# A change to a kernel

A Trainium2 kernel in raw Bass. Each change is traced through the code before it is run; then its result is given, and at the end why.

## The inputs

From the reference program:

~~~python
D_MODEL = 1024
BATCH = 1
SEQ = 512
DEPTH = 1
CHUNK = 64
Q_BLOCK = 128
N_HEADS = 8
QK_NOPE_DIM = 64
QK_ROPE_DIM = 32
V_HEAD_DIM = 64
Q_LORA_RANK = 512
KV_LORA_RANK = 256
MLA_WIDTH = N_HEADS * V_HEAD_DIM
ROPE_THETA = 10000.0
POOL_WINDOWS = (2, 4, 8, 16)
N_POOL_GROUPS = len(POOL_WINDOWS)
POOL_WIDTH = D_MODEL // 2
POOL_GROUP_DIM = POOL_WIDTH // N_POOL_GROUPS
MIX_WIDTH = MLA_WIDTH + POOL_WIDTH
IN_COLS = Q_LORA_RANK + KV_LORA_RANK + QK_ROPE_DIM + POOL_WIDTH
D_FF = 2816
LN_EPS = 1e-5
RMS_EPS = 1e-6
N_SUBLAYERS = 3
ALPHA = (2.0 * DEPTH) ** 0.25
BETA = (8.0 * DEPTH) ** -0.25
kernel_name = "hybrid_mla_multiscale_pool_macaron_deepnorm_adaln"
_drawn_inputs = setup_inputs
def setup_inputs(seed: int = 0) -> dict:
    key = jax.random.key(seed)
    ks = jax.random.split(key, 24)
    f32 = jnp.float32
    def nrm(k, shape, scale):
        return jax.random.normal(k, shape, f32) * scale
    x = jax.random.normal(ks[0], (BATCH, SEQ, D_MODEL), f32)
    c = jax.random.normal(ks[1], (BATCH, D_MODEL), f32)
    offsets = jax.random.randint(ks[2], (BATCH, 1), 0, 1024, dtype=jnp.int32)
    positions = offsets + jnp.arange(SEQ, dtype=jnp.int32)[None, :]
    return {
        'x': x,
        'c': c,
        'positions': positions,
        'ln_in_g': 1.0 + nrm(ks[3], (D_MODEL,), 0.02),
        'ln_in_b': nrm(ks[4], (D_MODEL,), 0.02),
        'w_ada': nrm(ks[5], (DEPTH, D_MODEL, N_SUBLAYERS * 3 * D_MODEL), 0.5 * D_MODEL ** -0.5),
        'b_ada': nrm(ks[6], (DEPTH, N_SUBLAYERS * 3 * D_MODEL), 0.02),
        'ffn1_w_in': nrm(ks[7], (DEPTH, D_MODEL, 2 * D_FF), D_MODEL ** -0.5),
        'ffn1_w_out': nrm(ks[8], (DEPTH, D_FF, D_MODEL), BETA * D_FF ** -0.5),
        'w_in': nrm(ks[9], (DEPTH, D_MODEL, IN_COLS), D_MODEL ** -0.5),
        'q_norm_g': 1.0 + nrm(ks[10], (DEPTH, Q_LORA_RANK), 0.02),
        'kv_norm_g': 1.0 + nrm(ks[11], (DEPTH, KV_LORA_RANK), 0.02),
        'w_uq': nrm(ks[12], (DEPTH, Q_LORA_RANK, N_HEADS * (QK_NOPE_DIM + QK_ROPE_DIM)), Q_LORA_RANK ** -0.5),
        'w_ukv': nrm(ks[13], (DEPTH, KV_LORA_RANK, N_HEADS * (QK_NOPE_DIM + V_HEAD_DIM)), KV_LORA_RANK ** -0.5),
        'pool_w': nrm(ks[14], (DEPTH, N_POOL_GROUPS, POOL_GROUP_DIM, POOL_GROUP_DIM), POOL_GROUP_DIM ** -0.5),
        'pool_b': nrm(ks[15], (DEPTH, N_POOL_GROUPS, POOL_GROUP_DIM), 0.02),
        'pool_scale': 1.0 + nrm(ks[16], (DEPTH, POOL_WIDTH), 0.02),
        'w_out': nrm(ks[17], (DEPTH, MIX_WIDTH, D_MODEL), BETA * MIX_WIDTH ** -0.5),
        'ffn2_w_in': nrm(ks[18], (DEPTH, D_MODEL, 2 * D_FF), D_MODEL ** -0.5),
        'ffn2_w_out': nrm(ks[19], (DEPTH, D_FF, D_MODEL), BETA * D_FF ** -0.5),
        'post_ln_g': 1.0 + nrm(ks[20], (DEPTH, N_SUBLAYERS, D_MODEL), 0.02),
        'post_ln_b': nrm(ks[21], (DEPTH, N_SUBLAYERS, D_MODEL), 0.02),
    }
def setup_inputs(seed=0):
    import zlib
    import numpy as np
    out = dict(_drawn_inputs(seed))
    spreads = {}
    factors = {'ln_in_g': 3.003,
     'ln_in_b': 2.864,
     'b_ada': 5.94,
     'q_norm_g': 8.0,
     'kv_norm_g': 8.0,
     'w_uq': 5.049,
     'pool_b': 8.0,
     'pool_scale': 8.0}
    for name, (base, spread) in spreads.items():
        noise = np.random.default_rng([zlib.crc32(name.encode()), seed]).standard_normal(out[name].shape)
        drawn = base * np.exp(spread * noise) if base else spread * noise
        out[name] = __import__('jax').numpy.asarray(drawn.astype(out[name].dtype))
    for name, factor in factors.items():
        out[name] = (out[name] * factor).astype(out[name].dtype)
    return out
~~~

## The kernel

This version passes the check below. Parts that the changes do not touch are left out, as marked.

~~~python
import math
from contextlib import ExitStack
import numpy as np
import concourse.bass as bass
from concourse import mybir
P = 128
TOK = 512
D = 1024
KD = D // P
D_FF = 2816
FT = D_FF // P
HEADS, NOPE, ROPE, VDIM = 8, 64, 32, 64
QR, KVR = 512, 256
KQ, KKV = QR // P, KVR // P
# ... lines 15 to 18 left out
QB = TOK // P
ALPHA = 2.0 ** 0.25
LN_EPS, RMS_EPS = 1e-5, 1e-6
SM_SCALE = (NOPE + ROPE) ** -0.5
# ... lines 23 to 28 stand in the diff
DOWN = DPM * KD
N_PROJ = 2 + 1 + KQ + NPG
MIX = N_PROJ + 1 + 1 + HEADS // 2 + KD
F1 = 0
F1_DOWN = F1 + UP
MX = F1_DOWN + DOWN
U_KNOPE = MX + N_PROJ
U_V = U_KNOPE + 1
U_UQ = U_V + 1
# ... lines 38 to 42 left out
C_LNG = 0
C_LNB = C_LNG + 4 * KD
C_BADA = C_LNB + 4 * KD
# ... lines 46 to 50 left out
C_SIGN = C_FREQ + 1
C_RCNT = C_SIGN + 1
C_ID = C_RCNT + PADW
COLS = C_ID + P
ADA = 9 * KD
ADA_FIRST = 2 * KD
RING_TILES = ADA - ADA_FIRST
# ... lines 58 to 74 left out
    return (r - two_pi if 2 * r > two_pi else r) / one
TWO_PI_PARTS = _parts(2.0 * math.pi, (12, 12, 0))
PI12_PARTS = _parts(_mod_two_pi(12), (12, 0))
# ... lines 78 to 89 stand in the diff
    with ExitStack() as ctx:
        def sb(name, shape, dt=F32, where=ctx):
            return where.enter_context(nc.sbuf_tensor(name, shape, dt))
        def sem(name):
            return ctx.enter_context(nc.semaphore(name))
        cols = sb("cols", [P, COLS])
        mod = sb("mod", [P, ADA])
        modb = sb("modb", [P, ADA])
# ... lines 98 to 101 left out
        h_hi = sb("h_hi", [P, KD, TOK], F32R)
        h_lo = sb("h_lo", [P, KD, TOK], F32R)
        x = sb("x", [P, KD, TOK])
        w_hi = sb("w_hi", [P, SLOTS, UNIT], F32R)
        w_lo = sb("w_lo", [P, SLOTS, UNIT], F32R)
        raw = sb("raw", [P, SLOTS, UNIT])
        act_t = sb("act_t", [P, 2, TOK])
        s_sum = sb("s_sum", [P, TOK])
        q_sum = sb("q_sum", [P, TOK])
        sq = sb("sq", [P, 2, TOK])
        var = sb("var", [P, TOK])
        y0 = sb("y0", [P, TOK])
        tmp = sb("tmp", [P, TOK])
        rstd = sb("rstd", [P, TOK])
        shift = sb("shift", [P, TOK])
        scale1 = sb("scale1", [P, 3, KD])
        G = sb("G", [P, 3, KD])
        B0 = scale1
        B = sb("B", [P, 3, KD])
        gate = sb("gate", [P, 3, KD])
        ag = sb("ag", [P, 3, KD])
# ... lines 123 to 132 stand in the diff
        c_act = sb("c_act", [P, D], F32, ffn_ctx)
        ada_ring = sb("ada_ring", [P, 2, D], F32, ffn_ctx)
        ffn_ctx.close()
        mix_ctx = ExitStack()
        cqn_hi = sb("cqn_hi", [P, KQ, TOK], F32R, mix_ctx)
        cqn_lo = sb("cqn_lo", [P, KQ, TOK], F32R, mix_ctx)
# ... lines 139 to 158 left out
        PT = [pt_even[:, :, :], u[:, :, PADW:PADW + TOK]]
        kr = V[:, 1, :]
        rope_t = tmp
        pos_i = V[:, 0, :].bitcast(I32)
        ang, turns, k1, k2, r1, r2, r3 = (Q[:, j, :] for j in range(7))
        bank = [ctx.enter_context(nc.psum_tensor(f"bank{b}", [P, TOK], F32)) for b in range(8)]
# ... lines 165 to 172 stand in the diff
        s_cact = sem("c_act_ready")
        s_ones, s_pad = sem("ones_ready"), sem("pad_ready")
        s_hi, s_lo = sem("w_hi_done"), sem("w_lo_done")
# ... lines 176 to 181 stand in the diff
        s_cc = [sem(f"shift_copied{p}") for p in range(4)]
        s_xs = [sem(f"x_shifted{p}") for p in range(4)]
        s_acc = [sem(f"sums_done{p}") for p in range(4)]
        s_st = [sem(f"stats_done{p}") for p in range(4)]
# ... lines 186 to 188 left out
        s_hf = [sem(f"h_full{p}") for p in range(4)]
        s_hh = [sem(f"h_hi_done{p}") for p in range(4)]
        s_hl = [sem(f"h_lo_done{p}") for p in range(4)]
        s_res = [sem(f"residual_scaled{p}") for p in range(4)]
        s_silu = [sem(f"silu_done{f}") for f in range(2)]
        s_prod = [sem(f"product_done{f}") for f in range(2)]
# ... lines 195 to 216 left out
        T_Q = T_V + QB
# ... lines 218 to 226 left out
        def group_ready(eng, t):
            if t < T_V:
                at = (s_grp, t - T_KN + 1) if t < T_V - 1 else (s_used, U_KNOPE + 1)
            elif t < T_Q:
                at = (s_grp, t - T_V + 4) if t < T_Q - 1 else (s_used, U_V + 1)
            elif t < T_PL:
                hd = t - T_Q
                at = (s_used, U_UQ + hd // 2 + 1) if hd % 2 else (s_grp, 7 + hd // 2)
# ... lines 235 to 240 stand in the diff
                yield (k, k if k < n else None, k - 1 if 0 <= k - 1 < n else None,
                       k - 3 if 0 <= k - 3 < n else None,
                       (k - 4) // QB if (k - 4) % QB == QB - 1 and 0 <= k - 4 < n else None,
# ... lines 244 to 253 stand in the diff
                if n >= SLOTS:
                    sp.wait_ge(s_lo, n - SLOTS + 1)
                sp.dma_start(raw[:, slot, 0:width], wunits[n][:, 0:width]).then_inc(s_raw[slot], 16)
            def ada(a):
# ... lines 258 to 275 stand in the diff
            sp.dma_start(pos_i, pos_rows).then_inc(s_pos, 16)
            for n in range(MX + SLOTS + LEAD, UNITS):
                unit(n)
            for m in range(KD):
                sp.wait_ge(s_hh[3], m + 1)
                sp.dma_start(outT[m], x[:, m, :]).then_inc(s_out, 16)
            sp.wait_ge(s_out, 16 * KD)
        @block.tensor
        def _(pe):
            mm = nc.tensor.matmul
            def mm3(out, lhs, rhs, first, last):
                (lh, ll), (rh, rl) = lhs, rhs
# ... lines 288 to 295 stand in the diff
                for j in range(3):
                    pe.wait_ge(s_lo, base + j + 1)
# ... lines 298 to 323 stand in the diff
            def stats_begin(p):
                pe.wait_ge(s_acc[p], 2 * (KD - 2))
                mm(bank[MEAN][:], ones_d[:], s_sum[:], start=True, stop=False)
                mm(bank[SQR][:], ones_d[:], q_sum[:], start=True, stop=False)
            def stats_end(p):
                pe.wait_ge(s_e[p], KD)
                mm(bank[MEAN][:], ones_d[:], x[:, KD - 1, :], start=False, stop=True).then_inc(s_st[p], 1)
                pe.wait_ge(s_sq[p], KD)
                mm(bank[SQR][:], ones_d[:], sq[:, (KD - 1) % 2, :], start=False, stop=True)\
                    .then_inc(s_st[p], 1)
            def down_tile(base, per, p, rhs, k_last, m, ready):
                y = bank[Y0 + m % 2][:]
                for j in range(per):
                    n = base + per * m + j
                    pe.wait_ge(s_lo, n + 1)
                    if j == 0 and m >= 2:
                        pe.wait_ge(s_e[p], m - 1)
                    for kk in range(k_last if j == per - 1 else KD):
                        k = KD * j + kk
                        if m == 0 and ready(k) is not None:
                            pe.wait_ge(*ready(k))
                        if m == 1 and k == (4 if per == 1 else KD):
# ... lines 346 to 352 stand in the diff
                for m in range(KD):
# ... lines 354 to 378 stand in the diff
                pe.wait_ge(s_lo, MX + t + 1)
                if t >= 4:
                    emptied(pe, t - 4)
                whole_unit(MX + t, bank[t % 4][:])
                if t == 4:
                    pe.wait_ge(s_msum, 1)
                    mm(bank[MEAN][:], ones_t[:], s_sum[:], start=True, stop=True).then_inc(s_mst, 1)
                if t == 7:
                    pe.wait_ge(s_msum, KQ)
                    mm(bank[SQR][:], ones_t[:], q_sum[:], start=True, stop=True).then_inc(s_mst, 1)
            pe.wait_ge(s_lo, U_KNOPE + 1)
            pe.wait_ge(s_ll, KKV)
            for j in range(HEADS // 2):
# ... lines 392 to 398 stand in the diff
            for j in range(QB):
# ... lines 400 to 409 stand in the diff
                t = T_Q + hd
                pe.wait_ge(s_lo, U_UQ + hd // 2 + 1)
# ... lines 412 to 418 stand in the diff
            for g in range(NPG):
                t = T_PL + g
                emptied(pe, t - 4)
                pe.wait_ge(s_win, POOLED[g])
                mm(bank[t % 4][:], poolw[:, g * P:(g + 1) * P], u[:, g, PADW:], start=True, stop=True)\
# ... lines 424 to 426 left out
            for step, k, _, kt, hv, _ in attn_steps():
                if k is not None:
                    hd, i = divmod(k, QB)
                    pe.wait_ge(s_q, hd + 1)
                    if k >= 3:
                        pe.wait_ge(s_exp, k - 2)
                    mm(bank[4 + k % 3][:, 0:(i + 1) * P], Q[0:NOPE + ROPE, hd, i * P:(i + 1) * P],
                       K[0:NOPE + ROPE, hd, 0:(i + 1) * P], start=True, stop=True).then_inc(s_s, 1)
                if kt is not None:
                    hd, i = divmod(kt, QB)
# ... lines 437 to 442 left out
                    for j in range(i + 1):
                        last = nc.tensor.transpose(out[:, j * P:(j + 1) * P],
                                                   prob[:, kt % 3, j * P:(j + 1) * P], ident)
                    last.then_inc(s_t, 1)
                if hv is not None:
                    pe.wait_ge(s_te, QB * (hv + 1))
# ... lines 449 to 451 left out
                    for j in range(QB):
                        last = mm(bank[hv // 2 % 2][r0:r0 + VDIM, j * P:],
                                  V[:, j, hv * VDIM:(hv + 1) * VDIM], PT[hv % 2][:, j, j * P:],
                                  start=j == 0, stop=j == QB - 1)
                    last.then_inc(s_pv, 1)
            down(U_OUT, 1, 2, h, KD,
                 lambda k: {0: (s_ml, HEADS), HEADS // 2: (s_pl, NPG)}.get(k))
            ffn(F2, 1, 2, a_hi2, a_lo2)
# ... lines 460 to 474 stand in the diff
            def root(p, mean_at):
                act.wait_ge(s_st[p], mean_at)
                fn(tmp[:], bank[MEAN][:], ACT.Square).then_inc(s_rq[p], 1)
                act.wait_ge(s_rv[p], 1)
                fn(y0[:], var[:], ACT.Ln).then_inc(s_rq[p], 1)
                act.wait_ge(s_rq[p], 2)
                fn(y0[:], y0[:], ACT.Exp, scale=-0.5).then_inc(s_rq[p], 1)
# ... lines 482 to 484 left out
            def h_split(p):
                for m in range(KD):
                    act.wait_ge(s_hf[p], m + 1)
                    fn(h_hi[:, m, :], act_t[:, m % 2, :], ACT.Copy).then_inc(s_hh[p], 1)
            def square(p, m):
                if m == 0:
                    return
                if m == 1:
                    act.wait_ge(s_xs[p], 1)
                    fn(q_sum[:], x[:, 0, :], ACT.Square).then_inc(s_sq[p], 1)
                act.wait_ge(s_e[p], m + 1)
                if m >= 3:
                    act.wait_ge(s_acc[p], 2 * (m - 2))
# ... lines 498 to 505 stand in the diff
                    if t < FT:
# ... lines 507 to 514 stand in the diff
                    for j in range(DPM):
                        n = base + UP + DPM * m + j + LEAD
                        if j == DPM - 1 and m < KD - 1:
                            square(p, m)
                        if n < UNITS:
                            act_hi(act, n)
                preload(2 + f, ACT.Ln)
                square(p, KD - 1)
                root(p, 1)
# ... lines 524 to 539 stand in the diff
                act.wait_ge(s_used, MX + t + 1)
                fn(dst, bank[t % 4][:], ACT.Copy)
                fn(sq_dst, bank[t % 4][:], ACT.Square).then_inc(s_eva, 1)
                act_hi(act, MX + t + LEAD)
            def rms_root(which):
                act.wait_ge(s_mv, 4 * which + 1)
                fn(y0[:], var[:], ACT.Ln).then_inc(s_ma, 1)
                act.wait_ge(s_ma, 2 * which + 1)
                fn(y0[:], y0[:], ACT.Exp, scale=-0.5).then_inc(s_ma, 1)
# ... lines 549 to 578 left out
            fn(rope_t[64:96, :], rope_t[64:96, :], ACT.Sin, scale=-1.0,
               bias=halfpi[64:96, :]).then_inc(s_ropet, 1)
            fn(rope_t[96:128, :], r1[96:128, :], ACT.Sin,
               scale=cols[96:128, C_SIGN:C_SIGN + 1]).then_inc(s_ropet, 1)
# ... lines 583 to 600 left out
            for step, k, _, kt, _, hm in attn_steps():
                if k is not None:
# ... lines 603 to 606 left out
                    fn(prob[:, k % 3, 0:(i + 1) * P], bank[4 + k % 3][:, 0:(i + 1) * P], ACT.Exp,
                       bias=nmax[:, k:k + 1], accum_out=psums[:, k:k + 1]).then_inc(s_exp, 1)
                if kt is not None:
                    hd, i = divmod(kt, QB)
# ... lines 611 to 616 left out
                if hm is not None:
                    act.wait_ge(s_pv, hm + 1)
                    r0 = VDIM * (hm % 2)
                    fn(h_hi[r0:r0 + VDIM, hm // 2, :], bank[hm // 2 % 2][r0:r0 + VDIM, :],
                       ACT.Copy).then_inc(s_mh, 1)
# ... lines 622 to 630 left out
            for m in range(KD):
                act.wait_ge(s_nx[3], 2 * m + 2)
                fn(x[:, m, :], x[:, m, :], ACT.Identity, scale=cols[:, C_LNG + 3 * KD + m:C_LNG + 3 * KD + m + 1],
                   bias=cols[:, C_LNB + 3 * KD + m:C_LNB + 3 * KD + m + 1]).then_inc(s_hh[3], 1)
        @block.vector
# ... lines 636 to 642 stand in the diff
                    dve.wait_ge(s_adadone, prev_done)
                stt(junk, slot_ap, 1.0, c_act[:], MUL, MUL, accum_out=mod[:, t:t + 1])\
                    .then_inc(s_adadone, 1)
            def ada_ring_tile(a):
                ada(ada_ring[:, a % 2, :], (s_ada[a % 2], 16 * (a // 2 + 1)), ADA_FIRST + a, ADA_FIRST + a)
            ncol = [0]
            def col(ins):
# ... lines 650 to 656 left out
            def derive_in(s):
                sh, sc = 3 * KD * s, 3 * KD * s + KD
                add_bias(sh, sh + 2 * KD)
                col(ts(scale1[:, s, :], modb[:, sc:sc + KD], 1.0, None, ADD))
                col(tt(G[:, s, :], scale1[:, s, :], c8(C_LNG + s * KD), MUL))
                col(tt(B0[:, s, :], scale1[:, s, :], c8(C_LNB + s * KD), MUL))
                col(tt(B[:, s, :], B0[:, s, :], modb[:, sh:sh + KD], ADD))
                col(ts(ag[:, s, :], c8(C_LNG + s * KD), ALPHA, None, MUL))
                col(ts(ab[:, s, :], c8(C_LNB + s * KD), ALPHA, None, MUL))
# ... lines 666 to 669 left out
            def root(p, both_at):
                dve.wait_ge(s_st[p], both_at)
                dve.wait_ge(s_rq[p], 1)
                stt(var[:], bank[SQR][:], LN_EPS, tmp[:], ADD, SUB).then_inc(s_rv[p], 1)
                dve.wait_ge(s_rq[p], 3)
                tt(tmp[:], y0[:], y0[:], MUL).then_inc(s_rv[p], 1)
                dve.wait_ge(s_rv[p], 2)
                stt(tmp[:], tmp[:], -0.5, var[:], MUL, MUL).then_inc(s_rv[p], 1)
                dve.wait_ge(s_rv[p], 3)
                stt(rstd[:], tmp[:], 1.5, y0[:], ADD, MUL).then_inc(s_rv[p], 1)
                dve.wait_ge(s_rv[p], 4)
                stt(shift[:], bank[MEAN][:], -1.0, rstd[:], MUL, MUL).then_inc(s_rv[p], 1)
            def h_full(p, m):
                dve.wait_ge(s_nx[p], 2 * m + 2)
                if m >= 2:
                    dve.wait_ge(s_hl[p], m - 1)
                ts(act_t[:, m % 2, :], x[:, m, :], G[:, p, m:m + 1], B[:, p, m:m + 1], MUL, ADD)\
                    .then_inc(s_hf[p], 1)
            def normalise(p, h_too=True):
                dve.wait_ge(s_rv[p], 4)
                def a(m):
                    tt(x[:, m, :], x[:, m, :], rstd[:], MUL).then_inc(s_nx[p], 1)
                def b(m):
                    if m == 0:
                        dve.wait_ge(s_rv[p], 5)
                    dve.wait_ge(s_nx[p], 2 * m + 1)
                    tt(x[:, m, :], x[:, m, :], shift[:], ADD).then_inc(s_nx[p], 1)
                a(0)
                for m in range(KD):
                    b(m)
                    if m + 1 < KD:
                        a(m + 1)
                    if h_too:
# ... lines 703 to 709 stand in the diff
                    cp(shift[:], bank[MEAN][:]).then_inc(s_cc[p], 1)
                if m >= 1:
                    dve.wait_ge(s_xs[p], m + 1)
                stt(x[:, m, :], bank[Y0 + m % 2][:], gate[:, p - 1, m:m + 1], x[:, m, :], MUL, ADD)\
                    .then_inc(s_e[p], 1)
# ... lines 715 to 727 stand in the diff
                            product(base, f, t - 1)
                if f == 0:
                    dve.wait_ge(s_adadone, ADA_FIRST + 2 * FT)
                    derive_gate(0)
                    derive_in(1)
                    derive_gate(1)
                for m in range(KD):
# ... lines 735 to 743 left out
                    if f == 0 and m == KD - 3:
                        dve.wait_ge(s_adadone, ADA)
                        derive_in(2)
                        derive_gate(2)
# ... lines 748 to 777 stand in the diff
            def rms_newton(which, src, scale):
                dve.wait_ge(s_mst, which + 1)
                b = 4 * which
                ts(var[:], src, scale, RMS_EPS, MUL, ADD).then_inc(s_mv, 1)
                dve.wait_ge(s_ma, 2 * which + 2)
                tt(tmp[:], y0[:], y0[:], MUL).then_inc(s_mv, 1)
                dve.wait_ge(s_mv, b + 2)
                stt(tmp[:], tmp[:], -0.5, var[:], MUL, MUL).then_inc(s_mv, 1)
                dve.wait_ge(s_mv, b + 3)
                stt(rstd[:], tmp[:], 1.5, y0[:], ADD, MUL).then_inc(s_mv, 1)
                dve.wait_ge(s_mv, b + 4)
            def u_out(g):
                dve.wait_ge(s_used, MX + 3 + KQ + g + 1)
                cp(u[:, g, PADW:], bank[(3 + KQ + g) % 4][:]).then_inc(s_evd, 1)
# ... lines 792 to 886 left out
            for step, k, kn, _, _, hm in attn_steps():
# ... lines 888 to 895 left out
                if kn is not None:
# ... lines 897 to 901 left out
                    ts(pr, pr, pinv[:, kn:kn + 1], None, MUL).then_inc(s_p, 1)
                if hm is not None:
                    dve.wait_ge(s_mh, hm + 1)
                    r0 = VDIM * (hm % 2)
                    tt(h_lo[r0:r0 + VDIM, hm // 2, :], bank[hm // 2 % 2][r0:r0 + VDIM, :],
                       h_hi[r0:r0 + VDIM, hm // 2, :].bitcast(F32), SUB).then_inc(s_ml, 1)
# ... lines 908 to 910 left out
            root(2, 2)
            normalise(2)
            ffn(F2, 1, 3)
# ... lines 914 to 924 stand in the diff
            def a_split(f, a_hi, a_lo, t):
                pool.wait_ge(s_ah[f], t + 1)
                tt(a_lo[:, t, :], act_t[:, t % 2, :], a_hi[:, t, :].bitcast(F32), SUB)\
# ... lines 928 to 934 stand in the diff
                    pool.wait_ge(s_e[p], m + 1)
                    if m == 1:
                        pool.wait_ge(s_xs[p], 1)
                        tt(s_sum[:], x[:, 0, :], x[:, 1, :], ADD).then_inc(s_acc[p], 1)
                    else:
                        pool.wait_ge(s_acc[p], 2 * m - 2)
                        tt(s_sum[:], s_sum[:], x[:, m, :], ADD).then_inc(s_acc[p], 1)
                    pool.wait_ge(s_sq[p], m + 1)
                    tt(q_sum[:], q_sum[:], sq[:, m % 2, :], ADD).then_inc(s_acc[p], 1)
            def ffn(f, p, a_hi, a_lo):
                for t in range(FT):
                    a_split(f, a_hi, a_lo, t)
                sums(p)
# ... lines 948 to 954 stand in the diff
            nc.gpsimd.memset(u[:, :, 0:PADW], 0.0).then_inc(s_pad, 1)
            pool.wait_ge(s_eva, 2)
            tt(s_sum[:], s_sum[:], sq[:, 0, :], ADD).then_inc(s_msum, 1)
            pool.wait_ge(s_eva, 4)
            tt(q_sum[:], q_sum[:], sq[:, 1, :], ADD).then_inc(s_msum, 1)
# ... lines 960 to 963 left out
            for j in (2, 3):
                pool.wait_ge(s_eva, 3 + j)
                pool.wait_ge(s_msum, j)
                tt(q_sum[:], q_sum[:], sq[:, j % 2, :], ADD).then_inc(s_msum, 1)
# ... lines 968 to 1002 left out
def kernel(**inputs):
# ... lines 1004 to 1010 left out
    for base, w_in, w_out in ((F1, "ffn1_w_in", "ffn1_w_out"), (F2, "ffn2_w_in", "ffn2_w_out")):
# ... lines 1012 to 1038 left out
        np.tile(1.0 / np.arange(1, PADW + 1), (P, 1)), np.eye(P)], 1).astype(np.float32)
    cols = np.concatenate([
        by_tile(a["ln_in_g"]), by_tile(a["post_ln_g"][0]), by_tile(a["ln_in_b"]),
# ... lines 1042 to 1048 stand in the diff
        "pos_rows": np.broadcast_to(a["positions"][0], (P, TOK)),
        "cols_in": cols,
        "pool_w": a["pool_w"][0].transpose(1, 0, 2).reshape(P, NPG * P),
# ... lines 1052 to 1056 left out
    args.append(nc.dram_tensor("outT", (KD, P, TOK), mybir.dt.float32, kind="ExternalOutput").ap())
# ... lines 1058 to 1060 left out
~~~

## The check

Each version is built for the chip and then run in the instruction-level simulator with its race detector on. The run must end, and the outputs must be finite and agree with the reference within bounds. A version can fail by a data race, a semaphore race, a deadlock, NaN or inf, wrong values, a read of memory that it has not written, or a refusal by the build. The simulator fills memory that was never written with NaN and refuses most reads of bytes that still belong to an earlier tile.

## Change 1, to the kernel above

~~~diff
--- before.py
+++ after.py
@@ -23,6 +23,8 @@
 MASKED = -3.0e38
 SLOTS = 4
 LEAD = 3
+EARLY = 6
+FIRST_RING = 12
 UNIT = KD * P
 UP = 2 * FT
 DPM = 3
@@ -78,12 +80,28 @@
 PI22_PARTS = _parts(_mod_two_pi(22), (12, 0))
 PI_CLAMP = 3.1415925
 ROPE_STEPS = 2 + 2 + 1 + 2 + 1 + 4 * (2 + len(TWO_PI_PARTS)) + 4 + 2 + 1
+def w_slot(n):
+    return n if n < EARLY else (n - EARLY) % SLOTS
+def w_before(n):
+    if n < EARLY:
+        return 0
+    return n - EARLY + 1 if n < EARLY + SLOTS else n - SLOTS + 1
+def split_next(base, i):
+    if base != F1:
+        return base + i + LEAD
+    if i < SLOTS:
+        return EARLY + i
+    return i + LEAD if i + LEAD >= EARLY + SLOTS else None
+def up_bank(f, t):
+    if f == 0:
+        return 2 * t if t < EARLY // 2 else 2 * ((t - EARLY // 2) % 2)
+    return 2 * (t % 2)
 def unit_width(n):
     for down, end in ((F1_DOWN, MX), (F2_DOWN, UNITS)):
         if down <= n < end and (n - down) % DPM == DPM - 1:
             return LAST_K * P
     return UNIT
-def build(nc, xT, wunits, ada_w, c_rows, pos_rows, cols_dram, pool_w, outT):
+def build(nc, x_rows, wunits, ada_w, c_rows, pos_rows, cols_dram, pool_w, outT):
     F32, F32R, BF16, I32 = (mybir.dt.float32, mybir.dt.float32r, mybir.dt.bfloat16, mybir.dt.int32)
     ALU, ACT, AX = mybir.AluOpType, mybir.ActivationFunctionType, mybir.AxisListType
     ADD, SUB, MUL = ALU.add, ALU.subtract, ALU.mult
@@ -123,10 +141,24 @@
         ab = sb("ab", [P, 3, KD])
         ones_t = sb("ones_t", [P, P])
         ones_d = sb("ones_d", [P, P])
-        margin = sb("margin", [P, 80])
+        margin = sb("margin", [P, 16])
         ident = cols[:, C_ID:C_ID + P]
+        def parts(n, lo, hi):
+            if SLOTS <= n < EARLY:
+                return w_hi_early[:, n - SLOTS, lo:hi], w_lo_early[:, n - SLOTS, lo:hi]
+            return w_hi[:, w_slot(n), lo:hi], w_lo[:, w_slot(n), lo:hi]
         with ExitStack() as start:
-            ada_first = sb("ada_first", [P, ADA_FIRST, D], F32, start)
+            ada_first = sb("ada_first", [P, FIRST_RING, D], F32, start)
+            x_tok = sb("x_tok", [P, QB, D], F32, start)
+            w_hi_early = sb("w_hi_early", [P, EARLY - SLOTS, UNIT], F32R, start)
+            w_lo_early = sb("w_lo_early", [P, EARLY - SLOTS, UNIT], F32R, start)
+            bn6 = sb("bn6", [P, QB, 2, 6], F32, start)
+            meanvar = sb("meanvar", [P, QB, 2], F32, start)
+            tvar = sb("tvar", [P, QB], F32, start)
+            ty0 = sb("ty0", [P, QB], F32, start)
+            ttmp = sb("ttmp", [P, QB], F32, start)
+            trstd = sb("trstd", [P, QB], F32, start)
+            tshift = sb("tshift", [P, QB], F32, start)
         ffn_ctx = ExitStack()
         a_hi1 = sb("a_hi1", [P, FT, TOK], F32R, ffn_ctx)
         a_lo1 = sb("a_lo1", [P, FT, TOK], F32R, ffn_ctx)
@@ -165,8 +197,8 @@
         Y0, MEAN, SQR = 4, 6, 7
         s_cols, s_pos = sem("cols_loaded"), sem("pos_loaded")
         s_c, s_poolw = sem("c_loaded"), sem("poolw_loaded")
-        s_x = [sem(f"x_loaded{i}") for i in range(2)]
-        s_ada1 = [sem(f"ada_first_loaded{i}") for i in range(4)]
+        s_x = [sem(f"x_loaded{i}") for i in range(QB)]
+        s_ada1 = [sem(f"ada_first_loaded{i}") for i in range(FIRST_RING)]
         s_raw = [sem(f"raw_loaded{i}") for i in range(SLOTS)]
         s_ada = [sem(f"ada_loaded{i}") for i in range(2)]
         s_adadone = sem("ada_tiles_done")
@@ -176,6 +208,10 @@
         s_used = sem("units_used")
         s_col = sem("derived_columns")
         s_out = sem("out_stored")
+        s_bn, s_tv, s_ta = sem("x_stats"), sem("x_root_dve"), sem("x_root_act")
+        s_xna, s_xnd = sem("x_normal_act"), sem("x_normal_dve")
+        s_tp, s_tfree = sem("x_transposed"), sem("x_copied")
+        s_fc, s_agb = sem("first_columns"), sem("residual_columns")
         s_e = [sem(f"e_done{p}") for p in range(4)]
         s_sq = [sem(f"sq_done{p}") for p in range(4)]
         s_cm = [sem(f"tile0_mean{p}") for p in range(4)]
@@ -235,6 +271,8 @@
             else:
                 at = (s_grp, 7 + HEADS // 2 + t - T_PL)
             eng.wait_ge(*at)
+        def res_done(p):
+            return (s_res[p], KD) if p else (s_tfree, KD)
         def attn_steps():
             n = HEADS * QB
             for k in range(n + 6):
@@ -244,10 +282,9 @@
                        (k - 5) // QB if (k - 5) % QB == QB - 1 and 0 <= k - 5 < n else None)
         @block.sync
         def _(sp):
-            for i in range(2):
-                sp.dma_start(x[:, 4 * i:4 * i + 4, :],
-                             xT[4 * i:4 * i + 4].rearrange("t p n -> p t n")).then_inc(s_x[i], 16)
             sp.dma_start(c_act[:], c_rows).then_inc(s_c, 16)
+            for t in range(QB):
+                sp.dma_start(x_tok[:, t, :], x_rows[t]).then_inc(s_x[t], 16)
             sp.dma_start(cols[:], cols_dram).then_inc(s_cols, 16)
             def unit(n):
                 slot, width = n % SLOTS, unit_width(n)
@@ -258,18 +295,25 @@
                 if a >= 2:
                     sp.wait_ge(s_adadone, ADA_FIRST + a - 1)
                 sp.dma_start(ada_ring[:, a % 2, :], ada_w[ADA_FIRST + a]).then_inc(s_ada[a % 2], 16)
-            for i in range(4):
-                sp.dma_start(ada_first[:, 4 * i:4 * i + 4, :],
-                             ada_w[4 * i:4 * i + 4].rearrange("t p n -> p t n")).then_inc(s_ada1[i], 16)
-                unit(i)
+            for k in range(KD):
+                for i, t in enumerate((KD + k, k)):
+                    a = 2 * k + i
+                    if a >= FIRST_RING:
+                        sp.wait_ge(s_adadone, a - FIRST_RING + 1)
+                    sp.dma_start(ada_first[:, a % FIRST_RING, :], ada_w[t])\
+                        .then_inc(s_ada1[a % FIRST_RING], 16)
+                if k < EARLY:
+                    unit(k)
             for a in range(2):
                 ada(a)
-            for n in range(SLOTS, SLOTS + LEAD):
+            for n in range(EARLY, EARLY + SLOTS):
                 unit(n)
-            for n in range(MX):
-                unit(n + SLOTS + LEAD)
-                if n + 2 < RING_TILES:
-                    ada(n + 2)
+            for i in range(RING_TILES - 2):
+                if split_next(F1, i) is not None:
+                    unit(split_next(F1, i) + SLOTS)
+                ada(i + 2)
+            for n in range(split_next(F1, RING_TILES - 3) + SLOTS + 1, MX + SLOTS + LEAD):
+                unit(n)
             sp.wait_ge(s_adadone, ADA)
             sp.wait_ge(s_used, MX)
             sp.dma_start(poolw[:], pool_w).then_inc(s_poolw, 16)
@@ -288,8 +332,8 @@
                 mm(out, lh, rh, start=first, stop=False)
                 mm(out, lh, rl, start=False, stop=False)
                 return mm(out, ll, rh, start=False, stop=last)
-            def w(slot, col):
-                return w_hi[:, slot, col:col + P], w_lo[:, slot, col:col + P]
+            def w(n, col):
+                return parts(n, col, col + P)
             def h(k):
                 return h_hi[:, k, :], h_lo[:, k, :]
             def first_units(base, p):
@@ -298,26 +342,58 @@
                 for k in range(KD):
                     pe.wait_ge(s_hh[p], k + 1)
                     for j in range(3):
-                        wh, wl = w((base + j) % SLOTS, k * P)
+                        wh, wl = w(base + j, k * P)
                         mm(bank[j][:], wh, h_hi[:, k, :], start=k == 0, stop=False)
                         mm(bank[j][:], wl, h_hi[:, k, :], start=False, stop=False)
                     pe.wait_ge(s_hl[p], k + 1)
                     for j in range(3):
-                        wh, _ = w((base + j) % SLOTS, k * P)
+                        wh, _ = w(base + j, k * P)
                         last = mm(bank[j][:], wh, h_lo[:, k, :], start=False, stop=k == KD - 1)
                         if k == KD - 1:
                             last.then_inc(s_used, 1)
             def whole_unit(n, out):
                 for k in range(KD):
-                    last = mm3(out, w(n % SLOTS, k * P), h(k), k == 0, k == KD - 1)
+                    last = mm3(out, w(n, k * P), h(k), k == 0, k == KD - 1)
                 last.then_inc(s_used, 1)
             def up(base, f, t, halves=range(2)):
                 for j in halves:
                     n = base + 2 * t + j
                     pe.wait_ge(s_lo, n + 1)
                     if j == 0 and t >= 2:
-                        pe.wait_ge(s_prod[f], t - 1)
-                    whole_unit(n, bank[2 * (t % 2) + j][:])
+                        pe.wait_ge(s_prod[f], t - 2 if f == 0 and t < EARLY // 2 + 2 else t - 1)
+                    whole_unit(n, bank[up_bank(f, t) + j][:])
+            def transpose_x(k):
+                if k >= 2:
+                    pe.wait_ge(s_tfree, k - 1)
+                for t in range(QB):
+                    last = nc.tensor.transpose(bank[6 + k % 2][:, t * P:(t + 1) * P],
+                                               x_tok[:, t, k * P:(k + 1) * P], ident)
+                last.then_inc(s_tp, 1)
+            def early_units():
+                pe.wait_ge(s_cols, 16)
+                pe.wait_ge(s_xna, 2)
+                pe.wait_ge(s_xnd, 2)
+                transpose_x(0)
+                transpose_x(1)
+                for k in range(KD - 1):
+                    if k < EARLY:
+                        pe.wait_ge(s_lo, k + 1)
+                        for kk in range(k):
+                            mm3(bank[k][:], w(k, kk * P), h(kk), kk == 0, False)
+                    pe.wait_ge(s_hh[0], k + 1)
+                    for j in range(min(k + 1, EARLY)):
+                        wh, wl = w(j, k * P)
+                        mm(bank[j][:], wh, h_hi[:, k, :], start=k == 0, stop=False)
+                        mm(bank[j][:], wl, h_hi[:, k, :], start=False, stop=False)
+                    if k + 2 < KD:
+                        transpose_x(k + 2)
+                    pe.wait_ge(s_hl[0], k + 1)
+                    for j in range(min(k + 1, EARLY)):
+                        mm(bank[j][:], w(j, k * P)[0], h_lo[:, k, :], start=False, stop=False)
+                pe.wait_ge(s_hh[0], KD)
+                pe.wait_ge(s_hl[0], KD)
+                for j in range(EARLY):
+                    mm3(bank[j][:], w(j, (KD - 1) * P), h(KD - 1), False, True).then_inc(s_used, 1)
             def shift_mean(p):
                 pe.wait_ge(s_e[p], 1)
                 mm(bank[MEAN][:], ones_t[:], x[:, 0, :], start=True, stop=True).then_inc(s_cm[p], 1)
@@ -346,7 +422,7 @@
                             shift_mean(p)
                         if m == KD - 1 and k == KD * (per - 1) + 4:
                             stats_begin(p)
-                        last = mm3(y, w(n % SLOTS, kk * P), rhs(k), k == 0,
+                        last = mm3(y, w(n, kk * P), rhs(k), k == 0,
                                    j == per - 1 and kk == k_last - 1)
                     last.then_inc(s_used, 1)
             def down(base, per, p, rhs, k_last, ready):
@@ -354,25 +430,21 @@
                     down_tile(base, per, p, rhs, k_last, m, ready)
                 stats_end(p)
             def ffn(base, f, p, a_hi, a_lo):
-                first_units(base, p)
-                up(base, f, 1, halves=(1,))
-                for t in range(2, FT):
-                    up(base, f, t)
+                if f == 0:
+                    early_units()
+                    for t in range(EARLY // 2, FT):
+                        up(base, f, t)
+                else:
+                    first_units(base, p)
+                    up(base, f, 1, halves=(1,))
+                    for t in range(2, FT):
+                        up(base, f, t)
                 def ready(k):
                     if k % 8 == 0 and k < 16:
                         return s_al[f], k + 8
                     return (s_al[f], k + 1) if k >= 16 else None
                 down(base + UP, DPM, p + 1, lambda k: (a_hi[:, k, :], a_lo[:, k, :]), LAST_K, ready)
             pe.wait_ge(s_ones, 2)
-            pe.wait_ge(s_x[0], 16)
-            mm(bank[MEAN][:], ones_t[:], x[:, 0, :], start=True, stop=True).then_inc(s_cm[0], 1)
-            pe.wait_ge(s_cc[0], 1)
-            for m in range(KD):
-                pe.wait_ge(s_e[0], m + 1)
-                mm(bank[MEAN][:], ones_d[:], x[:, m, :], start=m == 0, stop=m == KD - 1)
-                pe.wait_ge(s_sq[0], m + 1)
-                mm(bank[SQR][:], ones_d[:], sq[:, m % 2, :], start=m == 0, stop=m == KD - 1)\
-                    .then_inc(s_st[0], 1)
             ffn(F1, 0, 0, a_hi1, a_lo1)
             first_units(MX, 1)
             for t in range(3, N_PROJ):
@@ -392,7 +464,7 @@
                 t = T_KN + j
                 emptied(pe, t - 4)
                 for k in range(KKV):
-                    last = mm3(bank[t % 4][:], w(U_KNOPE % SLOTS, (k * 4 + j) * P),
+                    last = mm3(bank[t % 4][:], w(U_KNOPE, (k * 4 + j) * P),
                                (ckvn_hi[:, k, :], ckvn_lo[:, k, :]), k == 0, k == KKV - 1)
                 last.then_inc(s_used if j == HEADS // 2 - 1 else s_grp, 1)
             pe.wait_ge(s_lo, U_V + 1)
@@ -400,10 +472,10 @@
                 t = T_V + j
                 emptied(pe, t - 4)
                 for k in range(KKV):
-                    sl, c0 = U_V % SLOTS, k * HEADS * VDIM
+                    c0 = k * HEADS * VDIM
                     last = mm3(bank[t % 4][:],
                                (ckvn_hi[:, k, j * P:(j + 1) * P], ckvn_lo[:, k, j * P:(j + 1) * P]),
-                               (w_hi[:, sl, c0:c0 + HEADS * VDIM], w_lo[:, sl, c0:c0 + HEADS * VDIM]),
+                               parts(U_V, c0, c0 + HEADS * VDIM),
                                k == 0, k == KKV - 1)
                 last.then_inc(s_used if j == QB - 1 else s_grp, 1)
             for hd in range(HEADS):
@@ -412,7 +484,7 @@
                 pe.wait_ge(s_ll, KKV + KQ)
                 emptied(pe, t - 4)
                 for k in range(KQ):
-                    last = mm3(bank[t % 4][:], w((U_UQ + hd // 2) % SLOTS, (hd % 2 * KQ + k) * P),
+                    last = mm3(bank[t % 4][:], w(U_UQ + hd // 2, (hd % 2 * KQ + k) * P),
                                (cqn_hi[:, k, :], cqn_lo[:, k, :]), k == 0, k == KQ - 1)
                 last.then_inc(s_used if hd % 2 else s_grp, 1)
             pe.wait_ge(s_poolw, 16)
@@ -460,15 +532,15 @@
         def act_hi(act, n):
             slot, width = n % SLOTS, unit_width(n)
             act.wait_ge(s_raw[slot], 16 * (n // SLOTS + 1))
-            if n >= SLOTS:
-                act.wait_ge(s_used, n - SLOTS + 1)
-            nc.scalar.activation(w_hi[:, slot, 0:width], raw[:, slot, 0:width], ACT.Copy)\
+            if n >= EARLY:
+                act.wait_ge(s_used, w_before(n))
+            nc.scalar.activation(parts(n, 0, width)[0], raw[:, slot, 0:width], ACT.Copy)\
                 .then_inc(s_hi, 1)
         def dve_lo(dve, n):
             slot, width = n % SLOTS, unit_width(n)
             dve.wait_ge(s_hi, n + 1)
-            nc.vector.tensor_tensor(w_lo[:, slot, 0:width], raw[:, slot, 0:width],
-                                    w_hi[:, slot, 0:width].bitcast(F32), SUB).then_inc(s_lo, 1)
+            hi, lo = parts(n, 0, width)
+            nc.vector.tensor_tensor(lo, raw[:, slot, 0:width], hi.bitcast(F32), SUB).then_inc(s_lo, 1)
         @block.scalar
         def _(act):
             fn = nc.scalar.activation
@@ -498,8 +570,8 @@
                 fn(sq[:, m % 2, :], x[:, m, :], ACT.Square).then_inc(s_sq[p], 1)
             def up(base, f, a_hi):
                 for t in range(FT + 1):
-                    if t < FT:
-                        act_hi(act, base + 2 * t + LEAD)
+                    if t < FT and split_next(base, 2 * t) is not None:
+                        act_hi(act, split_next(base, 2 * t))
                     if t >= 1:
                         act.wait_ge(s_prod[f], t)
                         fn(a_hi[:, t - 1, :], act_t[:, (t - 1) % 2, :], ACT.Copy).then_inc(s_ah[f], 1)
@@ -507,8 +579,9 @@
                         act.wait_ge(s_used, base + 2 * t + 1)
                         if t >= 2:
                             act.wait_ge(s_al[f], t - 1)
-                        fn(act_t[:, t % 2, :], bank[2 * (t % 2)][:], ACT.Silu).then_inc(s_silu[f], 1)
-                        act_hi(act, base + 2 * t + 1 + LEAD)
+                        fn(act_t[:, t % 2, :], bank[up_bank(f, t)][:], ACT.Silu).then_inc(s_silu[f], 1)
+                        if split_next(base, 2 * t + 1) is not None:
+                            act_hi(act, split_next(base, 2 * t + 1))
             def ffn(base, f, p, a_hi):
                 up(base, f, a_hi)
                 for m in range(KD):
@@ -524,16 +597,31 @@
             act.wait_ge(s_c, 16)
             fn(c_act[:], c_act[:], ACT.Silu).then_inc(s_cact, 1)
             preload(0, ACT.Ln)
-            for m in range(KD):
-                act.wait_ge(s_e[0], m + 1)
-                if m >= 2:
-                    act.wait_ge(s_st[0], m - 1)
-                fn(sq[:, m % 2, :], x[:, m, :], ACT.Square).then_inc(s_sq[0], 1)
-            root(0, KD)
-            for n in range(LEAD):
-                act_hi(act, n)
+            act.wait_ge(s_tv, 1)
+            fn(ty0[:], tvar[:], ACT.Ln).then_inc(s_ta, 1)
+            act.wait_ge(s_ta, 1)
+            fn(ty0[:], ty0[:], ACT.Exp, scale=-0.5).then_inc(s_ta, 1)
             preload(1, ACT.Silu)
-            h_split(0)
+            act.wait_ge(s_tv, 5)
+            for t in (0, 2):
+                fn(x_tok[:, t, :], x_tok[:, t, :], ACT.Identity, scale=trstd[:, t:t + 1],
+                   bias=tshift[:, t:t + 1]).then_inc(s_xna, 1)
+            act_hi(act, 0)
+            for k in range(KD):
+                b = bank[6 + k % 2]
+                act.wait_ge(s_tp, k + 1)
+                act.wait_ge(s_fc, 4 * k + 4)
+                if k >= 2:
+                    act.wait_ge(s_hl[0], k - 1)
+                fn(act_t[:, k % 2, :], b[:], ACT.Identity, scale=G[:, 0, k:k + 1],
+                   bias=B[:, 0, k:k + 1]).then_inc(s_hf[0], 1)
+                act.wait_ge(s_hf[0], k + 1)
+                fn(h_hi[:, k, :], act_t[:, k % 2, :], ACT.Copy).then_inc(s_hh[0], 1)
+                act.wait_ge(s_agb, 2)
+                fn(x[:, k, :], b[:], ACT.Identity, scale=ag[:, 0, k:k + 1],
+                   bias=ab[:, 0, k:k + 1]).then_inc(s_tfree, 1)
+                if k + 1 < EARLY:
+                    act_hi(act, k + 1)
             ffn(F1, 0, 1, a_hi1)
             h_split(1)
             def latent(t, dst, sq_dst):
@@ -636,7 +724,8 @@
         def _(dve):
             tt, ts, stt, cp = (nc.vector.tensor_tensor, nc.vector.tensor_scalar,
                                nc.vector.scalar_tensor_tensor, nc.vector.tensor_copy)
-            junk_start, junk_ring = act_t[:, 0, :].bitcast(BF16), var[:].bitcast(BF16)
+            junk_ring = var[:].bitcast(BF16)
+            junks = [var[:].bitcast(BF16), tmp[:].bitcast(BF16)]
             def ada(slot_ap, loaded, t, prev_done, junk=junk_ring):
                 dve.wait_ge(*loaded)
                 if prev_done is not None:
@@ -703,7 +792,7 @@
                         h_full(p, m)
             def residual(p, m, ready_at):
                 if m == 0:
-                    dve.wait_ge(s_res[p - 1], KD)
+                    dve.wait_ge(*res_done(p - 1))
                 dve.wait_ge(s_used, ready_at)
                 if m == 1:
                     dve.wait_ge(s_cm[p], 1)
@@ -715,13 +804,14 @@
             def product(base, f, t):
                 dve.wait_ge(s_silu[f], t + 1)
                 dve.wait_ge(s_used, base + 2 * t + 2)
-                tt(act_t[:, t % 2, :], act_t[:, t % 2, :], bank[2 * (t % 2) + 1][:], MUL)\
+                tt(act_t[:, t % 2, :], act_t[:, t % 2, :], bank[up_bank(f, t) + 1][:], MUL)\
                     .then_inc(s_prod[f], 1)
             def ffn(base, f, p):
                 for t in range(FT + 1):
                     for j in range(2):
                         if t < FT:
-                            dve_lo(dve, base + 2 * t + j + LEAD)
+                            if split_next(base, 2 * t + j) is not None:
+                                dve_lo(dve, split_next(base, 2 * t + j))
                             if f == 0:
                                 ada_ring_tile(2 * t + j)
                         if j == 0 and t >= 1:
@@ -748,30 +838,37 @@
                 residual(p, KD - 1, base + UP + DPM * KD)
                 root(p, 2)
                 normalise(p, h_too=p < 3)
-            dve.wait_ge(s_cm[0], 1)
-            cp(shift[:], bank[MEAN][:]).then_inc(s_cc[0], 1)
-            dve.wait_ge(s_cc[0], 1)
-            for m in range(KD):
-                if m % 4 == 0:
-                    dve.wait_ge(s_x[m // 4], 16)
-                tt(x[:, m, :], x[:, m, :], shift[:], SUB).then_inc(s_e[0], 1)
+            for t in range(QB):
+                dve.wait_ge(s_x[t], 16)
+                for i in range(2):
+                    nc.vector.bn_stats(bn6[:, t, i, :], x_tok[:, t, i * TOK:(i + 1) * TOK])\
+                        .then_inc(s_bn, 1)
+                dve.wait_ge(s_bn, 3 * t + 2)
+                nc.vector.bn_aggr(meanvar[:, t, :], bn6[:, t, :, :]).then_inc(s_bn, 1)
+            dve.wait_ge(s_bn, 3 * QB)
+            ts(tvar[:], meanvar[:, :, 1], LN_EPS, None, ADD).then_inc(s_tv, 1)
+            dve.wait_ge(s_ta, 2)
+            tt(ttmp[:], ty0[:], ty0[:], MUL).then_inc(s_tv, 1)
+            dve.wait_ge(s_tv, 2)
+            stt(ttmp[:], ttmp[:], -0.5, tvar[:], MUL, MUL).then_inc(s_tv, 1)
+            dve.wait_ge(s_tv, 3)
+            stt(trstd[:], ttmp[:], 1.5, ty0[:], ADD, MUL).then_inc(s_tv, 1)
+            dve.wait_ge(s_tv, 4)
+            stt(tshift[:], meanvar[:, :, 0], -1.0, trstd[:], MUL, MUL).then_inc(s_tv, 1)
+            dve.wait_ge(s_tv, 5)
+            for t in (1, 3):
+                ts(x_tok[:, t, :], x_tok[:, t, :], trstd[:, t:t + 1], tshift[:, t:t + 1], MUL, ADD)\
+                    .then_inc(s_xnd, 1)
             dve.wait_ge(s_cact, 1)
-            for t in range(ADA_FIRST // 2):
-                ada(ada_first[:, t, :], (s_ada1[t // 4], 16), t, t if t else None,
-                    junk_start)
-            root(0, KD)
-            normalise(0, h_too=False)
-            for t in range(ADA_FIRST // 2, ADA_FIRST):
-                ada(ada_first[:, t, :], (s_ada1[t // 4], 16), t, t, junk_start)
-                n = (t - ADA_FIRST // 2) // 2
-                if t % 2 and n < LEAD:
-                    dve_lo(dve, n)
-            dve.wait_ge(s_adadone, ADA_FIRST)
+            for k in range(KD):
+                for i, t in enumerate((KD + k, k)):
+                    a = 2 * k + i
+                    ada(ada_first[:, a % FIRST_RING, :], (s_ada1[a % FIRST_RING], 16 * (a // FIRST_RING + 1)),
+                        t, a - 1 if a >= 2 else None, junks[a % 2])
+                if k < EARLY:
+                    dve_lo(dve, k)
             dve.wait_ge(s_cols, 16)
-            derive_in(0)
             col(ts(qg[:], cols[:, C_QG:C_QG + KQ], SM_SCALE, None, MUL))
-            for m in range(KD):
-                h_full(0, m)
             ffn(F1, 0, 1)
             def lo_after(n):
                 dve_lo(dve, n + LEAD)
@@ -914,11 +1011,26 @@
         @block.gpsimd
         def _(pool):
             tt, ts = nc.gpsimd.tensor_tensor, nc.gpsimd.tensor_scalar
+            def first_columns(k):
+                c0, done = 4 * k, s_fc
+                sc, sh = KD + k, k
+                pool.wait_ge(s_adadone, 2 * k + 2)
+                ts(scale1[:, 0, k:k + 1], mod[:, sc:sc + 1], 1.0, cols[:, C_BADA + sc:C_BADA + sc + 1],
+                    ADD, ADD).then_inc(done, 1)
+                tt(modb[:, sh:sh + 1], mod[:, sh:sh + 1], cols[:, C_BADA + sh:C_BADA + sh + 1], ADD)\
+                    .then_inc(done, 1)
+                pool.wait_ge(done, c0 + 2)
+                tt(G[:, 0, k:k + 1], scale1[:, 0, k:k + 1], cols[:, C_LNG + k:C_LNG + k + 1], MUL)\
+                    .then_inc(done, 1)
+                ts(B[:, 0, k:k + 1], scale1[:, 0, k:k + 1], cols[:, C_LNB + k:C_LNB + k + 1],
+                    modb[:, sh:sh + 1], MUL, ADD).then_inc(done, 1)
+            def h_low(p, m):
+                pool.wait_ge(s_hh[p], m + 1)
+                tt(h_lo[:, m, :], act_t[:, m % 2, :], h_hi[:, m, :].bitcast(F32), SUB)\
+                    .then_inc(s_hl[p], 1)
             def h_split(p):
                 for m in range(KD):
-                    pool.wait_ge(s_hh[p], m + 1)
-                    tt(h_lo[:, m, :], act_t[:, m % 2, :], h_hi[:, m, :].bitcast(F32), SUB)\
-                        .then_inc(s_hl[p], 1)
+                    h_low(p, m)
                 for m in range(KD):
                     ts(x[:, m, :], x[:, m, :], ag[:, p, m:m + 1], ab[:, p, m:m + 1], MUL, ADD)\
                         .then_inc(s_res[p], 1)
@@ -928,7 +1040,7 @@
                     .then_inc(s_al[f], 1)
             def sums(p):
                 pool.wait_ge(s_cc[p], 1)
-                pool.wait_ge(s_res[p - 1], KD)
+                pool.wait_ge(*res_done(p - 1))
                 for m in range(KD):
                     tt(x[:, m, :], x[:, m, :], shift[:], SUB).then_inc(s_xs[p], 1)
                 for m in range(1, KD - 1):
@@ -948,7 +1060,12 @@
             nc.gpsimd.memset(ones_t[:], 1.0 / P).then_inc(s_ones, 1)
             nc.gpsimd.memset(ones_d[:], 1.0 / D).then_inc(s_ones, 1)
             nc.gpsimd.memset(halfpi[:], math.pi / 2).then_inc(s_ones, 1)
-            h_split(0)
+            pool.wait_ge(s_cols, 16)
+            ts(ag[:, 0, :], cols[:, C_LNG:C_LNG + KD], ALPHA, 0.0, MUL, ADD).then_inc(s_agb, 1)
+            ts(ab[:, 0, :], cols[:, C_LNB:C_LNB + KD], ALPHA, 0.0, MUL, ADD).then_inc(s_agb, 1)
+            for k in range(KD):
+                first_columns(k)
+                h_low(0, k)
             ffn(0, 1, a_hi1, a_lo1)
             h_split(1)
             pool.wait_ge(s_hl[1], KD)
@@ -1042,7 +1159,7 @@
         by_tile(a["post_ln_b"][0]), by_tile(a["b_ada"][0]), by_tile(a["q_norm_g"][0]),
         by_tile(a["kv_norm_g"][0]), by_tile(a["pool_b"][0]), by_tile(a["pool_scale"][0]), const], 1)
     arrays = {
-        "xT": a["x"][0].T.reshape(KD, P, TOK),
+        "x_rows": a["x"][0].reshape(QB, P, D),
         "wunits": units,
         "ada_w": a["w_ada"][0].T.reshape(ADA, P, D),
         "c_rows": np.broadcast_to(a["c"][0], (P, D)),
~~~

### Trace

1. The diff, hunk by hunk.
- Constants and helpers: `EARLY`=6, `FIRST_RING`=12, `w_slot`, `w_before`, `split_next`, `up_bank`; `xT` becomes `x_rows`.
- SBUF: `margin` 80 to 16 columns; `start` now holds a 12-slot `ada_first`, `x_tok`, two early weight tiles, and statistics.
- Semaphores: four `s_x`, twelve `s_ada1`, nine new ones; `res_done`.
- SP: token-major x, interleaved ada tiles, units 0–5, then a new unit order.
- PE: `w(n, col)`, `transpose_x`, `early_units`, banks 0–5 for units and 6/7 for transposes.
- ACT: token root, normalisation of tiles 0 and 2, G/B and residual affines from PSUM.
- DVE: `bn_stats`, Newton, tiles 1 and 3, paired ada tiles with two junk buffers.
- Pool: `first_columns`, `ag`/`ab`, `h_low`. Host: `x_rows` reshaped to (QB, P, D).

2. Space. `start` takes 49152 + 16384 + 8192 + 8192 = 81920 bytes plus 192 + 32 + 80 = 82224. `a_hi1` and `a_lo1` take 2 × 45056 = 90112 at the same base. Hence `c_act` and `ada_ring`, which follow them, are not overlapped. `margin` shrinks by 256 bytes. The definition of `preload` is left out.

3. Does an early store into `a_hi1`/`a_lo1` hit live start data? `a_hi1` covers ada slots 0–10. ACT writes tile 0 after `s_prod[0]`>=1. On DVE, product 0 follows ring tile 0, whose `prev_done` is `ADA_FIRST + 0` = 16, so all sixteen ada reads are finished. The removed `dve.wait_ge(s_adadone, ADA_FIRST)` is thus replaced. `a_lo1` tiles 2–9 lie over `x_tok`; its last readers are transposes, and ACT waits `s_tp`>=8 before any `a_hi1`. Tiles 10–17 lie over the early weights; product 2 waits `s_used`>=6, and `a_split` 10 follows that. Tile 18 lies over the statistics, dead by then. Closed.

4. Ring of `ada_first`. For a=12, SP waits `s_adadone`>=1, so slot 0 was read by a=0; DVE then waits 16*(12//12+1)=32. a=15 waits 4 and uses slot 3. Only one load is outstanding per semaphore. Junk: tile a waits count a-1, so a-2, the last writer of `junks[a%2]`, is done. The first ring tile waits 16 before using `var`. Each junk is 1024 bf16 = 2048 bytes, exactly `var`'s row.

5. Token statistics. `bn_stats` takes 512 elements, twice per tile; `bn_aggr` waits 3t+2, and tvar waits 12. `s_tv` runs tvar 1, square 2, product 3, trstd 4, tshift 5; ACT and DVE both wait 5 before normalising. ACT has waited `s_tv`>=1 before Ln and `s_ta`>=1 before Exp, and DVE waits `s_ta`>=2. The arithmetic is (1.5 - 0.5·y0²·v)·y0 and -mean·rstd, which is right. `x_tok` has tokens on partitions, so the `[P,1]` scalars are per token.

6. Transposes. PE waits `s_cols` for `ident`, and `s_xna` and `s_xnd` at 2. `transpose_x(k)` for k>=2 waits `s_tfree`>=k-1, so ACT's second read of bank 6+k%2 for k-2 is done. The bank is read only after `s_tp`>=k+1. Both operands are fp32 in SBUF and the output is an fp32 bank. Loop trips k=0..5 issue transposes 2..7: eight in all. Later `shift_mean` writes bank 6 after `s_e[1]`, which follows DVE's wait for `s_tfree`>=8.

7. Accumulation in `early_units`. Unit 0 starts at k=0 with start=True. For k=1..5, unit k catches up with kk=0..k-1, start at kk=0; `s_hh` and `s_hl` up to k were awaited in trip k-1. Trip 6 adds k=6 to all six, and the tail adds k=7 with stop. Each bank holds one group, so no `first_mm` clears another's bits, which the Trainium skill's PSUM page warns of. Each unit sees k=0..7 once.

8. Can the startup wait cycle? ACT step k needs `s_tp` k+1, `s_fc` 4k+4 and `s_hl` k-1. Pool gives `s_fc` after `s_adadone`>=2k+2. DVE's `dve_lo(k)` needs `act_hi(k)`, issued after ACT step k-1, which needs only 2k ada tiles, already done. PE trip k waits `s_lo` k+1 and `s_hh` k+1; transposes for step k+1 were issued in trip k-1. SP's unit 4 waits `s_lo`>=1, unit 5 waits 2, then a=12 waits 1. All are served by earlier work. No cycle.

9. Columns. Pool computes scale1 = (mod+1)+bias, modb = mod+bias, waits for both, then G and B = scale1·lnb + shift. Both pointer scalars are fp32 and so have the same dtype, as the Trainium skill's VectorE page asks of its engine; it is not shown to forbid this on Pool. `B0 = scale1` is an alias, but slice 0 is no longer overwritten. `ag`/`ab` come before the columns, and ACT waits `s_agb`>=2. ACT's x is ag·xn+ab, the residual `h_split` used to produce; `res_done(0)` covers both DVE and Pool.

10. Is act_t safe? ACT step k waits `s_hl`>=k-1, so Pool has read the slot of k-2. The first Silu waits `s_used`>=1, given only after PE saw `s_hl`>=8. Closed.

11. Weight slots. Units 6..9 take slots 0..3 and wait `s_used` 1..4; unit 10 takes slot 0 and waits 7, the end of unit 6. `split_next` gives 6,7,8,9, none for i=4,5,6, then 10 at i=7 and 46 at i=43; the down code continues at 47. Every printed matmul on a weight unit reads it via `parts`, so the rotated mapping agrees.

12. Raw loads. After 6..9, SP emits 10..13, skips three, then 14 at i=7, up to 60 at i=53; `range(61, 75)` follows, then 75 on. Unit 14 waits `s_lo`>=11, which DVE does at i=7 after ring tile 6, loaded at SP i=4. Ring load i+2 waits for ring tile i, which DVE reaches with loads already issued. No hang.

13. Up banks. t=0,1,2 use 0,2,4; t=3 uses 0 and waits `s_prod`>=1; t=4 uses 2 and waits 2; t=5 uses 0 and waits 4. Silu and product use the same `up_bank`. `act_hi(10)` waits `s_used` 7; PE's unit 6 needs only `s_lo` 7 and product 0. Product 2 precedes `dve_lo(10)` and needs `s_used` 6. Banks 4/5 are reused by down after `s_al`>=8.

14. Left-out lines could hold absolute `s_col` waits or large `margin` indices; neither is printed. No fault was found in the printed lines. The riskiest access is `a_hi1` tile 0 over `ada_first`; ring tile 0's wait for 16 closes it. The forecast is a pass.

Verdict before the run: it passes the check (chance of passing: 83 in 100).

### Result

The version passed the check.

## Why change 1 passed

A near version deadlocked:

~~~text
DeadlockException: Deadlock detected!
simulate(): machine quiescent with 18 timeline(s) still parked — deadlock:
  core 0 I-113: parked on SemWait { wait: SyncWait { sync_type: semaphore, id: 131, ant_name: Some("w_lo_done"), wait_mode: sem_ge_imm, wait_value: Some(11), wait_reg: None }, receive_overhead_ns: 0 }
  core 0 I-5110: parked on SemWait { wait: SyncWait { sync_type: semaphore, id: 202, ant_name: Some("product_done0"), wait_mode: sem_ge_imm, wait_value: Some(3), wait_reg: None }, receive_overhead_ns: 8 }
[cut]
~~~

From that version to this one:

~~~diff
--- before.py
+++ after.py
@@ -310,7 +310,8 @@
                 unit(n)
             for i in range(RING_TILES - 2):
-                unit(i + EARLY + SLOTS)
+                if split_next(F1, i) is not None:
+                    unit(split_next(F1, i) + SLOTS)
                 ada(i + 2)
-            for n in range(EARLY + SLOTS + RING_TILES - 2, MX + SLOTS + LEAD):
+            for n in range(split_next(F1, RING_TILES - 3) + SLOTS + 1, MX + SLOTS + LEAD):
                 unit(n)
             sp.wait_ge(s_adadone, ADA)
~~~

The easiest break was the SP loop that feeds two consumers in one order: `unit(split_next(F1, i) + SLOTS)` and then `ada(i + 2)`. DVE splits unit 10 at index 7, because `split_next` gives 6 to 9 for indices 0 to 3 and `None` for 4, 5 and 6. Index 7 comes after ring tile 6.

The near version issued `unit(i + EARLY + SLOTS)` on every trip. At trip 4 it reached unit 14, which waits for `s_lo` >= 11, the split of unit 10. `ada(6)` stood behind that wait on SP. DVE could not pass ring tile 6 without it, so it never reached the split.

`w_lo_done` at 11 is the message's I-113, likely SP. I-5110 at `product_done0` >= 3 is likely ACT at t=3: product 2 stands behind ring tile 6 on DVE, and the printed PE waits ask for 2 and then 4, never 3.

With the `None` test, trips 4 to 6 issue only `ada(6)` to `ada(8)`, and unit 14 moves to trip 7. From there trip i needs unit i+3, split at DVE index i, which needs ring loads only up to i-1, issued by trip i-3.

The rule comes from the code: an in-order queue must not hold a load behind a wait that needs that load.

The trace in hindsight. The forecast was right. Step 12 decided it: "Unit 14 waits `s_lo`>=11, which DVE does at i=7 after ring tile 6, loaded at SP i=4" names the dependency on which the near version deadlocked. Its general claim, "which DVE reaches with loads already issued", was stated without a trip between; the recount bears it out.

The recounts agree, among them 82224 bytes, units up to 60 at trip 53, `range(61, 75)`, and the waits of 1, 2 and 4 on `s_prod`.

Step 9 left the Pool pointer scalars open, and step 14 the unseen `s_col` waits and `margin` indices. The pass settles these for the build and the simulator, not for the chip.

To carry over. When a change skips or shifts steps in a consumer's schedule, recount the loader's loop trip by trip: find the first load whose buffer wait needs a consumer step that stands behind another load issued later on the same queue.
